# A change to a kernel

A Trainium2 kernel in raw Bass. Each change is traced through the code before it is run; then its result is given, and at the end why.

## The inputs

From the reference program:

~~~python
D_MODEL = 1024
BATCH = 1
SEQ = 1024
DEPTH = 1
HEAD_DIM = 64
MIX_WIDTH = D_MODEL
A_WIDTH = D_MODEL // 4
A_HEADS = A_WIDTH // HEAD_DIM
A_DK = HEAD_DIM
A_DV = HEAD_DIM
B_WIDTH = D_MODEL // 2
B_BLOCKS = B_WIDTH // HEAD_DIM
B_CONV = 4
LRU_C = 8.0
C_WIDTH = MIX_WIDTH - A_WIDTH - B_WIDTH
C_HEADS = C_WIDTH // HEAD_DIM
C_DV = HEAD_DIM
C_DK = C_DV // 2
C_GATE_RANK = 16
C_GATE_NORM = 16.0
CHUNK = 64
D_FF = 2688
FFN_CONV = 3
EPS = 1e-6
F_FLOOR = 1e-20
IN_SIZES = (A_HEADS * A_DK, A_HEADS * A_DK, A_HEADS * A_DV, A_HEADS * A_DV,
            B_WIDTH, B_WIDTH,
            C_HEADS * C_DK, C_HEADS * C_DK, C_WIDTH, C_WIDTH, C_GATE_RANK)
IN_SPLITS = tuple(int(s) for s in np.cumsum(IN_SIZES)[:-1])
IN_COLS = int(sum(IN_SIZES))
DEPTH_2 = 2
D_MIX = D_MODEL
DIFF_HEADS = D_MIX // 256
DIFF_QK_DIM = HEAD_DIM
DIFF_V_DIM = 2 * HEAD_DIM
DSA_HEADS = D_MIX // 256
DSA_DIM = HEAD_DIM
IDX_HEADS = D_MIX // 128
IDX_DIM = HEAD_DIM
FOX_HEADS = D_MIX // 256
def setup_inputs(seed=0):
    out = dict(first_inputs(seed))
    for name, value in second_inputs(seed + 1).items():
        if name != "x":
            out[name + "_2"] = value
    return out
def setup_inputs(seed=0):
    import zlib
    import numpy as np
    out = dict(_drawn_inputs(seed))
    spreads = {}
    factors = {'hgrn_norm': 3.836,
     'rg_b_a': 6.26,
     'rg_b_x': 4.231,
     'gla_b_gate': 4.09,
     'gla_norm': 3.833,
     'b_f_2': 64.0,
     'lam_q1_2': 4.803,
     'lam_k1_2': 7.592,
     'lam_q2_2': 3.426,
     'lam_k2_2': 3.443,
     'g_subln_2': 22.646}
    for name, (base, spread) in spreads.items():
        noise = np.random.default_rng([zlib.crc32(name.encode()), seed]).standard_normal(out[name].shape)
        drawn = base * np.exp(spread * noise) if base else spread * noise
        out[name] = jnp.asarray(drawn.astype(out[name].dtype))
    for name, factor in factors.items():
        out[name] = (out[name] * factor).astype(out[name].dtype)
    return out
~~~

## The kernel

This version passes the check below. Parts that the changes do not touch are left out, as marked.

~~~python
import math
from contextlib import ExitStack
import numpy as np
import concourse.bass as bass
from concourse import mybir
FP32 = mybir.dt.float32
FP32R = mybir.dt.float32r
BF16 = mybir.dt.bfloat16
INT32 = mybir.dt.int32
ACT = mybir.ActivationFunctionType
ALU = mybir.AluOpType
AX = mybir.AxisListType
P = 128
S = 1024
D = 1024
NT = S // P
KT = D // P
HALF = 512
# ... lines 19 to 23 left out
NEG = -1e30
D_FF = 2688
FT = D_FF // P
DEPTH_2 = 2
ALPHA = (2 * DEPTH_2) ** 0.25
IDX_SCALE = 512 ** -0.5
# ... lines 30 to 35 stand in the diff
def _const_columns():
    at = 0
    for name, width in (("ident", P), ("causal", P), ("pick", 4 * P),
                        ("level", 7 * 64), ("heads", 8), ("cos", S), ("sin", S), ("sums", 9 * P)):
        CONST_AT[name] = (at, width)
        at += width
# ... lines 42 to 44 left out
ROPE_AT = CONST_AT["cos"][0]
SUMS_AT = CONST_AT["sums"][0]
def constants():
    c = np.zeros((P, CONST_WIDTH), np.float32)
    def put(name, value):
        at, width = CONST_AT[name]
# ... lines 51 to 57 left out
        block = i // b
        level[:, n, :] = (j[:, None] // (2 * b) == block[None, :]) & (j[:, None] % (2 * b) < b)
    put("level", level.reshape(P, -1))
    heads = np.zeros((P, 4, 2))
    for n, (first, dk) in enumerate(PASS_ROWS):
# ... lines 63 to 71 left out
    cos, sin = np.cos(angle).T, np.sin(angle).T
# ... lines 73 to 86 left out
        self.psum = ctx.enter_context(nc.psum_tensor("psum", [P, 8, HALF], FP32))
        self.sems, self.sem_ctx = [], ctx.enter_context(ExitStack())
    def sem(self, name):
        s = self.sem_ctx.enter_context(self.nc.semaphore(name))
        self.sems.append(s)
        return s
# ... lines 93 to 95 left out
            def _(sp):
                for sem in self.sems[0::5]:
                    sp.sem_clear(sem)
            @block.gpsimd
            def _(pool):
                for sem in self.sems[1::5]:
                    pool.sem_clear(sem)
            @block.scalar
            def _(act):
                for sem in self.sems[2::5]:
                    act.sem_clear(sem)
            @block.vector
            def _(dve):
                for sem in self.sems[3::5]:
                    dve.sem_clear(sem)
            @block.tensor
            def _(pe):
                for sem in self.sems[4::5]:
                    pe.sem_clear(sem)
        self.sem_ctx.close()
        self.sems = []
    def pair(self, n):
        return self.psum[:, 2 * n:2 * n + 2, :].rearrange("p b n -> p (b n)")
class Own:
    def __init__(self, eng, sem, base=0):
        self.eng, self.sem, self.base, self.n = eng, sem, base, 0
# ... lines 122 to 125 left out
    def wait(self, n=None):
        self.eng.wait_ge(self.sem, self.base + (self.n if n is None else n))
    def then(self, instruction):
        self(instruction)
        self.wait()
def sbuf(nc, stack, name, shape, dtype=FP32, side="left"):
    return stack.enter_context(nc.sbuf_tensor(name, shape, dtype, side=side))[(slice(None),) * len(shape)]
SPAN, PLACE = 256, 128
def in_step(nc, stack, name):
    at = (nc.sbuf_base + 31) // 32 * 32
    if (PLACE - at) % SPAN:
        stack.enter_context(nc.sbuf_tensor(f"{name}_step", [P, (PLACE - at) % SPAN], mybir.dt.uint8))
def operand(nc, stack, name, shape):
    in_step(nc, stack, name)
    return sbuf(nc, stack, name, shape, FP32R)
def twin(nc, stack, name, shape):
    at = nc.sbuf_base
    plain = sbuf(nc, stack, name, shape)
    rest = nc.alloc_sbuf_tensor_at(f"{name}_rest", shape, FP32R, offset=at)[(slice(None),) * len(shape)]
# ... lines 145 to 147 left out
def norm_stage(kit, tag, X, XT, ident, gain, bias=None, eps=EPS, keep=False, rest=None,
# ... lines 149 to 153 left out
    gain_in, squares, stats, root, rows, turned, copied, parted, dve_own = (
        kit.sem(f"{tag}_{n}") for n in ("gain_in", "squares", "stats", "root", "rows", "turned", "copied",
                                        "parted", "dve_own"))
    with ExitStack() as mem:
        G = sbuf(nc, mem, f"{tag}_G", [P, D])
        B = sbuf(nc, mem, f"{tag}_B", [P, D]) if layer else None
        H = None if keep else sbuf(nc, mem, f"{tag}_H", [P, 2, D])
# ... lines 161 to 189 left out
            def _(pool):
                if beside is not None:
                    beside(pool)
                if ahead is not None:
                    ahead.part(pool, 0)
# ... lines 195 to 246 left out
            def _(pe):
                for t in range(NT):
                    src = X[:, t, :] if keep else H[:, t % 2, :]
                    pe.wait_ge(rows, t + 1)
                    if t >= 2:
                        pe.wait_ge(copied if rest is None else parted, t - 1)
                    for k in range(KT):
                        last = pe.transpose(kit.pair(t % 2)[:, k * P:(k + 1) * P],
                                            src[:, k * P:(k + 1) * P], ident)
                    last.then_inc(turned, 1)
# ... lines 257 to 259 left out
def three_products(pe, out, a1, a2, b1, b2, start, stop):
    pe.matmul(out, a1, b1, start=start, stop=False)
    pe.matmul(out, a1, b2, start=False, stop=False)
    return pe.matmul(out, a2, b1, start=False, stop=stop)
# ... lines 264 to 267 left out
    w1, w2 = (a.rearrange("p (k m) -> p k m", k=KT) for a in (w1, w2))
    for c in range(2):
        at = slice(c * HALF, (c + 1) * HALF)
# ... lines 271 to 276 left out
        dst, src = slice(32 * to, 32 * to + 32), slice(32 * (to ^ 1), 32 * (to ^ 1) + 32)
# ... lines 278 to 280 left out
    n_pairs, slots, PARTS, turns = 4, place.shape[1], 2, rot.shape[1]
    U = len(ropes)
    w_in = [kit.sem(f"{tag}_w_in{s}") for s in range(slots)]
    swapped = [kit.sem(f"{tag}_swapped{n}") for n in range(turns)]
    (products, taken, dve_own, scaled, rope_in, split, rounded, bank_done, wide_taken, high_done, low_done) = (
        kit.sem(f"{tag}_{n}") for n in ("products", "taken", "dve_own", "scaled", "rope_in", "split", "rounded",
                                        "bank_done", "wide_taken", "high_done", "low_done"))
    with ExitStack() as mem:
        W = place
        W1 = operand(nc, mem, f"{tag}_W1", [P, PARTS, 1024])
        W2 = operand(nc, mem, f"{tag}_W2", [P, PARTS, 1024])
        table = sbuf(nc, mem, f"{tag}_table", [P, 2 * S])
        cos, sin = table[:, 0:S], table[:, S:2 * S]
        with nc.Block() as block:
            @block.sync
            def _(sp):
                for i, (src, width) in enumerate(items):
                    if i >= slots:
                        sp.wait_ge(split, i - slots + 1)
                    sp.dma_start(W[:, i % slots, 0:width], src).then_inc(w_in[i % slots], 16)
                    if i == 0:
                        sp.dma_start(table, rope).then_inc(rope_in, 16)
# ... lines 303 to 326 left out
            def _(act):
                for n in range(U + 1):
                    if n < U:
                        act.wait_ge(scaled, n + 1)
                        if n >= turns:
                            act.wait_ge(taken, n - turns + 1)
                        turn_halves(act, partner[:, n % turns, :], rot[:, n % turns, :], swapped[n % turns])
                    if 0 < n <= len(halves):
                        plain, high, _ = halves[n - 1]
                        act.wait_ge(taken, n)
                        act.activation(high, plain, ACT.Copy).then_inc(high_done, 1)
                for t in range(NT):
                    act.wait_ge(bank_done, t + 1)
                    wide.take(act, kit.psum[:, t, 0:wide.width], t).then_inc(wide_taken, 1)
            @block.gpsimd
            def _(pool):
                for i, (_, width) in enumerate(items):
                    w, w1, w2 = W[:, i % slots, 0:width], W1[:, i % PARTS, 0:width], W2[:, i % PARTS, 0:width]
                    pool.wait_ge(w_in[i % slots], 16 * (i // slots + 1))
                    if i >= PARTS:
                        pool.wait_ge(products, i - PARTS + 1)
                    pool.tensor_copy(w1, w).then_inc(rounded, 1)
                    pool.wait_ge(rounded, i + 1)
                    pool.tensor_tensor(w2, w, w1.bitcast(FP32), ALU.subtract).then_inc(split, 1)
                    if 0 <= i - 3 < len(halves):
                        plain, high, low = halves[i - 3]
                        pool.wait_ge(high_done, i - 2)
                        pool.tensor_tensor(low, plain, high.bitcast(FP32), ALU.subtract).then_inc(low_done, 1)
# ... lines 355 to 377 left out
    PARTS, SLOTS = 2, 2
# ... lines 379 to 381 left out
        self.W, self.W1, self.W2 = (alias(f"mix_W{n}", shape, t, at + i * 2 * S * 4)
                                    for i, (n, t) in enumerate((("", FP32), ("1", FP32R), ("2", FP32R))))
        self.w_in = [kit.sem(f"mix_w_in{s}") for s in range(self.SLOTS)]
        self.split, self.rounded = kit.sem("mix_split"), kit.sem("mix_rounded")
        self.items = [(d["w_in_lr"], KT * 16) if m is None else (d["w_in_feat"][m], S) for m in MIX_ORDER]
# ... lines 387 to 389 left out
        src, width = self.items[i]
# ... lines 391 to 393 left out
        w, w1, w2 = (a[:, i % 2, 0:width] for a in (self.W, self.W1, self.W2))
# ... lines 395 to 400 left out
    NB, N_PAIRS, PARTS, SLOTS = 4, 3, weights.PARTS, weights.SLOTS
    W1, W2, split, items = weights.W1, weights.W2, weights.split, weights.items
    U, CLR_UNIT, ON_ACT = len(MIX_ORDER), 9, 12
    (products, taken_act, taken_dve, bank_done, wide_taken, params, blocks, zeroed, ready, conv, gates,
     sig, decay, root, gelu, done, own_d, own_a, gp_params, low, gp_own, sg, lns, made, low_read, also_in) = (
# ... lines 406 to 409 left out
    dst = ([BX[:, j, 3:3 + S] for j in range(NB)] + [BG[:, j, :] for j in range(NB)]
           + [K[:, 2, :], CLR[:, :], AF[:, 0, :], AF[:, 1, :], Q[:, 2, :], Q[:, 0, :], Q[:, 1, :]])
    rows_of_half = lambda V: V.rearrange("p t n -> p (t n)").rearrange("p (j n) -> p j n", j=NB)
    XC, R = rows_of_half(VA), rows_of_half(VC)
    GI = [AF[:, 0, :], AF[:, 1, :], LF[:, 0, :], LF[:, 1, :]]
    TH = [K[:, 1, :], Q[:, 0, :], Q[:, 1, :], Q[:, 2, :]]
    A = BX[:, :, 3:3 + S]
# ... lines 417 to 454 left out
            def _(pool):
                for i in range(1, len(items)):
                    if i >= PARTS:
                        pool.wait_ge(products, i - PARTS + 1)
                    weights.part(pool, i)
# ... lines 460 to 663 left out
     placed, out_done, out_taken, upd_done, upd_taken, own_d, state_set) = (
# ... lines 665 to 669 left out
    U = 6
    flat = X.rearrange("p t n -> p (t n)")
# ... lines 672 to 701 left out
            def _(sp):
                sp.wait_ge(mixed, U)
                closing.load(sp)
            @block.gpsimd
            def _(pool):
                n = 0
                for v in CLEARED:
                    p, half = v // 2, v % 2
                    if p:
                        pool.wait_ge(out_done, NT * (p - 1) + CH * (half + 1))
                    stale = (slice(64, P), slice(0, 64)), (), (slice(32, 64), slice(64, P)), (slice(0, 32), slice(32, 64))
                    at = slice(CH * half, CH * (half + 1))
                    for h, r in enumerate(stale[p]):
                        if n:
                            pool.wait_ge(cleared, n)
                        pool.memset(QW[r, :, at, h, :], 0.0).then_inc(cleared, 1)
                        n += 1
                pool.wait_ge(cleared, n)
                closing.lows(pool)
# ... lines 721 to 934 left out
                def keys(u):
                    pe.wait_ge(mixed, u + 1)
                    if u == 0:
                        pe.wait_ge(bent, ROUNDS + 2)
                    for n in range(CH):
                        m = CH * (u % 2) + n
                        last = pe.transpose(kit.psum[:, 5, n * P:(n + 1) * P], KL[:, m * P:(m + 1) * P], ident)
                    last.then_inc(kt_done, 1)
# ... lines 943 to 1030 left out
    H = 8
# ... lines 1032 to 1035 left out
     ln_root, normed, ln_turned, copied, parted, own_d) = (kit.sem(f"co_{n}") for n in (
         "gain_in", "gf_in", "ot_in0", "ot_in1", "sq", "sums", "root", "rows", "turned", "ot_high", "ot_low", "w_high", "w_low",
         "products", "added", "squared", "ln_root", "normed", "ln_turned", "copied", "parted", "own_d"))
    flat = H1.rearrange("p k n -> p (k n)")
# ... lines 1040 to 1062 left out
            def _(sp):
                for n, g in enumerate(gains):
                    sp.dma_start(G[:, 256 * n:256 * n + 256], bcast(g)).then_inc(gain_in, 16)
                for t in range(NT):
                    sp.dma_start(X[:, t, :], x_in[t * P:(t + 1) * P, :]).then_inc(x_ready[t], 16)
                for c in range(2):
                    if c:
                        sp.wait_ge(products, NT)
                    to = four(OT_raw[c][1])
                    at = slice(c * HALF, (c + 1) * HALF)
                    sp.dma_start(to[:, 0:2, :], closing.w_view[:, 0:2, at]).then_inc((ot_in0, ot_in1)[c], 16)
                    sp.dma_start(to[:, 2:4, :], closing.w_view[:, 6:8, at]).then_inc((ot_in0, ot_in1)[c], 16)
                sp.dma_start(GF, bcast(gain_ffn)).then_inc(gf_in, 16)
                sp.wait_ge(products, 2 * NT)
                for i in range(ff.RAW):
                    ff.load(sp, 0, i)
            @block.gpsimd
            def _(pool):
                pool.wait_ge(w_high, 1)
                pool.tensor_tensor(b1, r1, piece(0).bitcast(FP32), ALU.subtract).then_inc(w_low, 1)
                for c in range(2):
                    high, low = OT_W[c][0].bitcast(FP32), OT_raw[c][1]
                    pool.wait_ge(w_low, c + 1)
                    pool.wait_ge(w_high, c + 2)
                    pool.tensor_tensor(OT_W[c][1], low, high, ALU.subtract
                                       ).then_inc(w_low, 1)
                for i in range(ff.SLOTS):
                    ff.part(pool, 0, i)
# ... lines 1091 to 1220 left out
    GROUP, RAW, SLOTS = 7, 4, 2
# ... lines 1222 to 1224 left out
        raw, parts, room = [P, self.RAW, KT * P], [P, self.SLOTS, KT * P], [P, self.GROUP, S]
        part_bytes, room_bytes = self.SLOTS * KT * P * 4, self.GROUP * S * 4
        self.W, self.W_low = (alias(n, raw, t, at_raw) for n, t in (("ffn_W", FP32), ("ffn_W_low", FP32R)))
# ... lines 1228 to 1235 left out
        self.W1 = alias("ffn_W1", parts, FP32R, at_parts)
        self.W2 = alias("ffn_W2", parts, FP32R, at_parts + part_bytes)
        self.PR2 = alias("ffn_PR2", room, FP32R, at_parts + 2 * part_bytes)
        self.end = at_parts + 2 * part_bytes + room_bytes
        self.w_in = [kit.sem(f"ffn_w_in{s}") for s in range(self.RAW)]
        self.split, self.rounded, self.begun = kit.sem("ffn_split"), kit.sem("ffn_rounded"), kit.sem("ffn_begun")
# ... lines 1242 to 1252 left out
        w, w1, w2 = (a[:, i % n, 0:self.width(i)] for a, n in ((self.W, self.RAW), (self.W1, self.SLOTS), (self.W2, self.SLOTS)))
# ... lines 1254 to 1258 left out
def ffn_stage(kit, ff, XT, REST, X, d, ident, XD):
    GROUP, GROUPS, RAW, SLOTS, ITEMS = ff.GROUP, ff.GROUPS, ff.RAW, ff.SLOTS, ff.ITEMS
    W, W_low, W1, W2, PR1, PR2, G, Y = ff.W, ff.W_low, ff.W1, ff.W2, ff.PR1, ff.PR2, ff.G, ff.Y
    nc = kit.nc
    w_in, split, rounded = ff.w_in, ff.split, ff.rounded
    width = ff.width
    params, padded, used, banks, gate_out, conv, gelu, val_out, parts, added, own_d = (
        kit.sem(f"ffn_{n}") for n in ("params", "padded", "used", "banks", "gate_out", "conv", "gelu", "val_out", "parts",
                                      "added", "own_d"))
# ... lines 1268 to 1271 left out
    late_in, gain_in, late_high, late_low, closed, finals, squared, root, normed, turned, copied, parted, stored = (
        kit.sem(f"ffn_{n}") for n in ("late_in", "gain_in", "late_high", "late_low", "closed", "finals", "squared", "root",
                                      "normed", "turned", "copied", "parted", "stored"))
    with ExitStack() as mem:
# ... lines 1276 to 1284 left out
        with nc.Block() as block:
# ... lines 1286 to 1334 left out
            def _(pe):
# ... lines 1336 to 1387 left out
                for t in range(NT):
# ... lines 1389 to 1393 left out
                    for j in range(GROUP):
                        if t == 0:
                            pe.wait_ge(late_low, j + 1)
                        _, high, low = late(j)
# ... lines 1398 to 1495 left out
def first_block(kit, ctx, residual, XD, half_size, C, d):
# ... lines 1497 to 1502 left out
        pool.tensor_copy(causalb, C("causal")).then_inc(set_once, 1)
    kit.free_at = nc.sbuf_base
# ... lines 1505 to 1511 left out
    with ExitStack() as mem:
        X = sbuf(nc, mem, "X_in", [P, NT, D])
        norm_stage(kit, "mixnorm", X, H1, ident, d["norm_mix"], rest=H2, load=d["x"], beside=halve, ahead=weights)
    mix = ExitStack()
    with mix:
        at_raw = nc.sbuf_base
        BG_low = alias("BG_low", [P, 4, S], FP32R, nc.sbuf_base)
        BG = sbuf(nc, mix, "BG", [P, 4, S])
        shared = nc.sbuf_base
        BX = sbuf(nc, mix, "BX", [P, 4, 3 + S])
        OM, OM_rounded = (alias(n, [P, NT, 512], dtype, shared) for n, dtype in (("OM", FP32), ("OM_rounded", FP32R)))
        in_step(nc, mix, "VA")
        VA = sbuf(nc, mix, "VA", [P, NT, 512])
        VA_rounded = alias("VA_rounded", [P, NT, 512], FP32R, nc.sbuf_base - NT * 512 * 4)
        VC = sbuf(nc, mix, "VC", [P, NT, 512])
# ... lines 1527 to 1536 left out
        level, heads = tables[:, 0:7 * 64], tables[:, 7 * 64:7 * 64 + 8]
# ... lines 1538 to 1547 left out
        gla_stage(kit, Q, K, LF, VA, VC, OM, F1, F2, LFT, ident, level, heads,
# ... lines 1549 to 1551 left out
        with gla:
            sbuf(nc, gla, "held", [P, 12 * HALF + 5 * S])
            X = sbuf(nc, residual, "X", [P, NT, D], side="right")
            closing_stage(kit, closing, OM, OM_rounded, VA_rounded, (d["hgrn_norm"], d["gla_norm"]), X, d["x"], H1, H2, F1,
                          GF, d["norm_ffn"], ident, ff)
    ffn_stage(kit, ff, H1, H2, X, d, ident, XD)
    return H1, H2
# ... lines 1559 to 1599 stand in the diff
                for t in range(NT):
                    n = P * (t + 1)
# ... lines 1602 to 1608 stand in the diff
                                                           ALU.mult, ALU.add)
                        else:
                            ins = dve.tensor_scalar(out, R[:, j % SLOTS, 0:n], VS[:, t, 64 + h:65 + h], None,
                                                    ALU.mult)
                        ins.then_inc(added, 1)
                    dve.wait_ge(added, (t + 1) * H)
                    own.then(dve.tensor_reduce(AM[:, t:t + 1], out, AX.X, ALU.max, apply_absolute_value=True))
                    dve.tensor_tensor(out[:, t * P:n], out[:, t * P:n], causal, ALU.add).then_inc(done, 1)
                dve.wait_ge(done, NT)
class TopK:
    ON_ACT = (2, 4, 6)
    ON_DVE = (3, 5, 7)
    def __init__(self, kit, mem, IS, AM, MB, B, R, causal):
        nc = kit.nc
        self.IS, self.AM, self.MB, self.B, self.R, self.causal = IS, AM, MB, B, R, causal
        self.own_d, self.act_mid, self.act_count = (kit.sem(f"tk_{n}") for n in ("own_d", "act_mid", "act_count"))
        N = 3
        small = lambda n, shape, dtype=FP32: sbuf(nc, mem, f"tk_{n}", shape, dtype)
        self.last, self.left = (small(n, [P, N]) for n in ("last", "left"))
        self.mid, self.cnt, self.keep, self.lo, self.hi = (
            small(n, [P, 2 * N]) for n in ("mid", "cnt", "keep", "lo", "hi"))
        self.need, self.low = (kit.psum[:, 7, 8 * n:8 * n + 2 * N] for n in range(2))
        self.steps, self.top = small("steps", [P, BISECTIONS]), small("top", [P, 1])
        self.one = small("one", [P, 1], BF16)
        self.rounds = 0
    def keys(self, t):
        return slice(keys_at(t), keys_at(t) + P * (t + 1))
    def count_on_act(self, act, upto):
        for i in range(self.rounds, min(upto, BISECTIONS)):
            act.wait_ge(self.act_mid, i + 1)
            for n, t in enumerate(self.ON_ACT):
                last = act.activation(self.MB[:, self.keys(t)], self.IS[:, self.keys(t)], ACT.Sign,
                                      scale=-1.0, bias=self.mid[:, 3 + n:4 + n], accum_out=self.cnt[:, 3 + n:4 + n])
            last.then_inc(self.act_count, 1)
        self.rounds = max(self.rounds, upto)
    def search(self, dve):
        MB, IS, AM = self.MB, self.IS, self.AM
        N = 3
        T0 = TOPK // P
        own = Own(dve, self.own_d)
        hi, mid, keep, steps, top = self.hi, self.mid, self.keep, self.steps, self.top
        low, lo = self.low, self.lo
# ... lines 1651 to 1664 left out
        for t in range(T0):
            own(dve.tensor_copy(MB[:, keys_at(t) + t * P:keys_at(t) + (t + 1) * P], self.causal))
        for i in range(BISECTIONS):
            dve.tensor_scalar(mid, low, steps[:, i:i + 1], None, ALU.add).then_inc(self.act_mid, 1)
            dve.wait_ge(self.act_mid, i + 1)
            for n, t in enumerate(self.ON_DVE):
                own(dve.tensor_scalar(MB[:, self.keys(t)], IS[:, self.keys(t)], mid[:, n:n + 1], 0.0,
                                      ALU.is_lt, ALU.add, accum_out=self.cnt[:, n:n + 1]))
            dve.wait_ge(self.act_count, i + 1)
            own.wait()
            own.then(dve.tensor_tensor(keep, self.cnt, self.need, ALU.is_le))
            own.then(dve.scalar_tensor_tensor(low, keep, steps[:, i:i + 1], low, ALU.mult, ALU.add))
        own.then(dve.tensor_copy(lo, low))
        own.then(dve.tensor_scalar(mid, lo, -1.0, None, ALU.mult))
        own.then(dve.tensor_tensor(mid, mid, lo, ALU.max))
# ... lines 1680 to 1713 stand in the diff
    swapped = [kit.sem(f"tk_swapped{n}") for n in range(TURNS)]
    kept = [kit.sem(f"tk_kept{n}") for n in range(2)]
    put = [kit.sem(f"tk_put{n}") for n in range(RING)]
    (rounded, split, products, copied, rope_in, scaled, added, dve_own, bank_done, wide_taken) = (
        kit.sem(f"tk_{n}") for n in ("rounded", "split", "products", "copied", "rope_in", "scaled", "added",
                                     "dve_own", "bank_done", "wide_taken"))
    with ExitStack() as mem:
        W = sbuf(nc, mem, "tk_W", [P, SLOTS, 1024])
        W1 = operand(nc, mem, "tk_W1", [P, PARTS, 1024])
        W2 = operand(nc, mem, "tk_W2", [P, PARTS, 1024])
        table = sbuf(nc, mem, "tk_table", [P, 2 * S])
        cos, sin = table[:, 0:S], table[:, S:2 * S]
        with nc.Block() as block:
            @block.sync
            def _(sp):
                for i, (src, width) in enumerate(items):
                    if i >= SLOTS:
                        sp.wait_ge(split, i - SLOTS + 1)
                    sp.dma_start(W[:, i % SLOTS, 0:width], src).then_inc(w_in[i % SLOTS], 16)
                    if i == SLOTS:
                        sp.dma_start(table, rope).then_inc(rope_in, 16)
            @block.gpsimd
            def _(pool):
                for i, (_, width) in enumerate(items):
                    w, w1, w2 = W[:, i % SLOTS, 0:width], W1[:, i % PARTS, 0:width], W2[:, i % PARTS, 0:width]
                    pool.wait_ge(w_in[i % SLOTS], 16 * (i // SLOTS + 1))
                    if i >= PARTS:
                        pool.wait_ge(products, i - PARTS + 1)
                    pool.tensor_copy(w1, w).then_inc(rounded, 1)
                    pool.wait_ge(rounded, i + 1)
                    pool.tensor_tensor(w2, w, w1.bitcast(FP32), ALU.subtract).then_inc(split, 1)
# ... lines 1745 to 1770 left out
            def _(act):
                for u in range(COPIED):
# ... lines 1773 to 1777 left out
                    if u < FOX:
                        act.activation(staged[u % 2], out, ACT.Copy, scale=fox[u]).then_inc(copied, 1)
                        to = FQD[:, u, :]
                    else:
                        act.activation(staged[u % 2], out, ACT.Silu).then_inc(copied, 1)
                        to = GATE[:, u - FOX, :]
                    act.wait_ge(copied, u + 1)
                    act.dma_start(to, staged[u % 2]).then_inc(kept[u % 2], 16)
                topk.count_on_act(act, BISECTIONS)
                for n in range(ROPES + 1):
                    if n < ROPES:
                        act.wait_ge(scaled, n + 1)
                        if n >= TURNS:
                            act.wait_ge(added, n - TURNS + 1)
                        turn_halves(act, partner[:, n % TURNS, :], rot[:, n % TURNS, :], swapped[n % TURNS])
                    if n:
                        act.wait_ge(added, n)
                        act.dma_start(DQD[:, n - 1, :], staged[(n - 1) % RING]).then_inc(put[(n - 1) % RING], 16)
                for n, t in enumerate(WIDE_ORDER):
                    act.wait_ge(bank_done, n + 1)
                    act.activation(DV[:, t, :], kit.psum[:, t, :], ACT.Copy).then_inc(wide_taken, 1)
                for n, sem in enumerate(put):
                    act.wait_ge(sem, 16 * len(range(n, ROPES, RING)))
# ... lines 1801 to 1814 stand in the diff
                    out = kit.pair((COPIED + n) % n_pairs)
                    scale = QK_SCALE if n < ROPES // 2 else 1.0
                    if n >= RING:
                        dve.wait_ge(put[n % RING], 16 * (n // RING))
                    own(dve.scalar_tensor_tensor(staged[n % RING], out, scale, cos, ALU.mult, ALU.mult))
                    if n >= TURNS:
                        dve.wait_ge(swapped[n % TURNS], 64 * (n // TURNS))
                    dve.scalar_tensor_tensor(rot[:, n % TURNS, :], out, scale, sin, ALU.mult, ALU.mult
                                             ).then_inc(scaled, 1)
# ... lines 1824 to 1829 stand in the diff
        e = min(n, c + HALF)
        for step, (a, b) in enumerate(((0, 0), (0, 1), (1, 0))):
            for m in range(2):
                pe.matmul(at(m)[:, c:e], qs[a][64 * m:64 * m + 64, :], ks[b][64 * m:64 * m + 64, c:e],
                          start=step == 0, stop=step == 2 and e < n and not more)
def score_bank(kit, j, m, n):
    return kit.pair(m)[:, 0:n] if n > HALF else kit.psum[:, 2 * m + j % 2, 0:n]
def blocks_of(jobs):
    groups = []
    for i, t in enumerate(jobs):
        for b in range(0, t + 1, 4):
            groups.append((i, b, min(t + 1, b + 4)))
    return groups
def attend_stage(kit, tag, q, k, v, O, out_at, room, ident, identb, mask, masked_all, decay=None, beside=None,
# ... lines 1844 to 1847 left out
    RING = 4
    rows = [t for t, p in jobs for m in range(2)]
    groups = blocks_of(rows)
    scored, greatest, exped, turned, taken_a, taken_v, summed, out, own_d, aside = (
        kit.sem(f"{tag}_{n}") for n in ("scored", "greatest", "exped", "turned", "taken_a", "taken_v",
                                        "summed", "out", "own_d", "aside"))
# ... lines 1854 to 1869 left out
            def _(sp):
                if load is not None:
                    load(sp)
            @block.gpsimd
            def _(pool):
                if beside is not None:
                    beside(pool, aside)
# ... lines 1877 to 1994 left out
def diff_stage(kit, tag, heads, Q, K, v, O, identb, causalb, ident, minus_lam):
# ... lines 1996 to 1998 left out
    RING, LAG = 3, 2
# ... lines 2000 to 2314 left out
            def _(pool):
                def weights(c):
                    pool.wait_ge(w_high, 2 * c + 1)
                    pool.tensor_tensor(w_part(W2, c, 0), w_part(W, c, 0), w_part(W1, c, 0).bitcast(FP32), ALU.subtract
                                       ).then_inc(w_low_pool, 1)
                def mix(t):
                    pool.wait_ge(mix_high, t + 1)
                    pool.tensor_tensor(XM2[:, t % 2], XM[:, t % 2], XM1[:, t % 2].bitcast(FP32), ALU.subtract
                                       ).then_inc(mix_low, 1)
                weights(0)
                mix(0)
                weights(1)
                for t in range(1, NT):
                    mix(t)
# ... lines 2329 to 2436 left out
def layer(kit, l, XD, XT, REST, DQ, C, LAM, OM, GATE, FQD, DQD, half_size, d):
    nc = kit.nc
    ident, causal = C("ident"), C("causal")
    identb, causalb = half_size
    rope = d["constants"][:, ROPE_AT:ROPE_AT + 2 * S]
    w_feat, w_tok = d["w2_feat"][l], d["w2_tok"][l]
    ends = ExitStack()
    flat = OM.rearrange("p h n -> p (h n)")
    slots_of = lambda c, e: flat[:, c * S:e * S].rearrange("p (s n) -> p s n", n=S)
# ... lines 2446 to 2449 left out
    VS = sbuf(nc, early, "VS", [P, NT, 332])
    FB = sbuf(nc, early, "FB", [P, S], BF16)
    pickb = sbuf(nc, early, "pickb", [P, 4, P], BF16)
    pick = C("pick").rearrange("p (h n) -> p h n", h=4)
    prepare = Prepare(kit, early, l, LAM, VS, FB, ident, d)
    AM = sbuf(nc, early, "AM", [P, NT])
    MB = sbuf(nc, early, "MB", [P, KEYS], BF16)
    index = ExitStack()
    IQ = sbuf(nc, index, "IQ", [P, 5, S])
    items = [(w_feat[m], S) for m in range(8)]
    items += rows_of(w_tok, 0, 332)
    dst = [SQ[:, j, :] for j in range(3)] + [IQ[:, j, :] for j in range(5)]
    ropes = [(dst[m], QK_SCALE if m < 2 else IDX_SCALE if 3 <= m < 7 else 1.0) for m in range(8)]
    wide = Wide(332, lambda act, bank, t: act.activation(VS[:, t, :], bank, ACT.Copy))
    product_stage(kit, "pa", XT, REST, items, ropes, rope, place=slots_of(0, 6), partner=slots_of(6, 8),
# ... lines 2465 to 2478 stand in the diff
    FQ, FQ_rest = twin(nc, gates, "FQ", [P, 4, S])
    FQ_high = sbuf(nc, gates, "FQ_high", [P, 4, S], FP32R)
    fq_in, dq_in = kit.sem("fq_in"), kit.sem("dq_in")
    prepared = ExitStack()
    prepare.room(prepared, OS[:, :, 256:HALF])
    def load_queries(sp):
        sp.dma_start(FQ, FQD).then_inc(fq_in, 16)
        sp.dma_start(DQ, DQD).then_inc(dq_in, 16)
    def split_queries(pool, done):
        pool.memset(FB, 0.0).then_inc(prepare.zeroed, 1)
        pool.tensor_copy(pickb, pick).then_inc(prepare.picked, 1)
        pool.wait_ge(fq_in, 16)
        for j in range(4):
            pool.tensor_copy(FQ_high[:, j, :], FQ[:, j, :]).then_inc(done, 1)
            pool.wait_ge(done, 2 * j + 1)
            pool.tensor_tensor(FQ_rest[:, j, :], FQ[:, j, :], FQ_high[:, j, :].bitcast(FP32), ALU.subtract
                               ).then_inc(done, 1)
# ... lines 2496 to 2517 left out
def second_block(kit, residual, XD, XT, REST, half_size, C, d):
    nc = kit.nc
    with ExitStack() as mem:
        LAM = sbuf(nc, mem, "LAM", [P, 2])
        OM = sbuf(nc, mem, "OM2", [P, 2, NT * HALF])
        GATE, FQD, DQD = (nc.dram_tensor(n, (P, m, S), FP32).ap() for n, m in (("GATE", KT), ("FQD", 4), ("DQD", 8)))
# ... lines 2524 to 2541 left out
            def _(sp):
                sp.dma_start(CONST[:, :], d["constants"][:, 0:FIRST_AT]).then_inc(loaded, 16)
                sp.wait_ge(loaded, 16)
# ... lines 2545 to 2596 left out
~~~

## The check

Each version is built for the chip and then run in the instruction-level simulator with its race detector on. The run must end, and the outputs must be finite and agree with the reference within bounds. A version can fail by a data race, a semaphore race, a deadlock, NaN or inf, wrong values, a read of memory that it has not written, or a refusal by the build. The simulator fills memory that was never written with NaN and refuses most reads of bytes that still belong to an earlier tile.

## Change 1, to the kernel above

~~~diff
--- before.py
+++ after.py
@@ -30,6 +30,7 @@
 TOPK = 256
 BISECTIONS = 32
 QK_SCALE = 64 ** -0.5
+GATES_BESIDE = 3
 LEVELS = [64, 32, 16, 8, 4, 2, 1]
 PASS_ROWS = [(0, 64), (0, 64), (0, 32), (64, 32)]
 CONST_AT = {}
@@ -1559,41 +1560,91 @@
 def keys_at(t):
     return P * t * (t + 1) // 2
 KEYS = keys_at(NT)
-def index_stage(kit, IQ, VS, IS, AM, causal, prepare):
+def index_stage(kit, IQ, VS, IS, AM, causal, prepare, XT, rest, items, staged, GATE, first):
     nc = kit.nc
-    scored, bent, added, done, own_d = (kit.sem(f"ix_{n}") for n in ("scored", "bent", "added", "done", "own_d"))
-    H = 8
-    SLOTS = 4
+    H, SLOTS, PAIRS, PARTS, UNIT_PAIR, CHUNKS = 8, 4, 3, 2, 3, 2 * KT
+    U = len(items)
+    (scored, bent, added, done, own_d, rounded, split, products, copied) = (
+        kit.sem(f"ix_{n}") for n in ("scored", "bent", "added", "done", "own_d", "rounded", "split", "products",
+                                     "copied"))
+    w_in = [kit.sem(f"ix_w_in{s}") for s in range(PARTS)]
+    kept = [kit.sem(f"ix_kept{n}") for n in range(2)]
+    steps = [(t, h, c) for t in range(NT) for h in range(0, H, 2) for c in range(0, P * (t + 1), HALF)]
+    end_of = lambda t, c: min(P * (t + 1), c + HALF)
+    heads = [(t, h) for t in range(NT) for h in range(H)]
+    bent_by = [2 * max(s for s, (tt, hh, _) in enumerate(steps) if (tt, hh) == (t, h - h % 2)) + h % 2 + 1
+               for t, h in heads]
+    share = [end_of(t, c) - c for t, h, c in steps[:-4]]
+    upto = [min(CHUNKS * U, CHUNKS * U * sum(share[:s + 1]) // sum(share)) for s in range(len(steps))]
+    last_step = [[s for s in range(len(steps)) if upto[s] >= CHUNKS * (u + 1)][0] for u in range(U)]
     with ExitStack() as mem:
         R = sbuf(nc, mem, "ix_R", [P, SLOTS, S])
+        W = sbuf(nc, mem, "ix_W", [P, PARTS, 1024])
+        W1 = operand(nc, mem, "ix_W1", [P, PARTS, 1024])
+        W2 = operand(nc, mem, "ix_W2", [P, PARTS, 1024])
         with nc.Block() as block:
             @block.sync
             def _(sp):
+                for i, src in enumerate(items):
+                    if i >= PARTS:
+                        sp.wait_ge(split, i - PARTS + 1)
+                    sp.dma_start(W[:, i % PARTS, :], src).then_inc(w_in[i % PARTS], 16)
                 prepare.load(sp)
+            @block.gpsimd
+            def _(pool):
+                for i in range(U):
+                    w, w1, w2 = (a[:, i % PARTS, :] for a in (W, W1, W2))
+                    pool.wait_ge(w_in[i % PARTS], 16 * (i // PARTS + 1))
+                    if i >= PARTS:
+                        pool.wait_ge(products, i - PARTS + 1)
+                    pool.tensor_copy(w1, w).then_inc(rounded, 1)
+                    pool.wait_ge(rounded, i + 1)
+                    pool.tensor_tensor(w2, w, w1.bitcast(FP32), ALU.subtract).then_inc(split, 1)
             @block.tensor
             def _(pe):
-                for t in range(NT):
-                    n = P * (t + 1)
-                    for h in range(0, H, 2):
-                        j = t * H + h
-                        if j >= SLOTS:
-                            pe.wait_ge(bent, j + 1 - SLOTS + 1)
-                        for c in range(0, n, HALF):
-                            e = min(n, c + HALF)
-                            for m in range(2):
-                                rows = slice(64 * m, 64 * m + 64)
-                                last = pe.matmul(kit.pair((j + m) % SLOTS)[:, c:e], IQ[rows, h // 2, t * P:(t + 1) * P],
-                                                 IQ[rows, 4, c:e], start=True, stop=True)
-                                if e == n:
-                                    last.then_inc(scored, 1)
+                def chunk(n):
+                    u, c, k = n // CHUNKS, n % CHUNKS // KT, n % KT
+                    if n % CHUNKS == 0:
+                        pe.wait_ge(split, u + 1)
+                        if u:
+                            pe.wait_ge(copied, u)
+                    w1, w2 = (a[:, u % PARTS, k * P:(k + 1) * P] for a in (W1, W2))
+                    at = slice(c * HALF, (c + 1) * HALF)
+                    last = three_products(pe, kit.pair(UNIT_PAIR)[:, at], w1, w2, XT[:, k, at], rest[:, k, at],
+                                          k == 0, k == KT - 1)
+                    if n % CHUNKS == CHUNKS - 1:
+                        last.then_inc(products, 1)
+                for s, (t, h, c) in enumerate(steps):
+                    e = end_of(t, c)
+                    if s >= PAIRS:
+                        pe.wait_ge(bent, 2 * (s - PAIRS) + 2)
+                    for m in range(2):
+                        rows = slice(64 * m, 64 * m + 64)
+                        pe.matmul(kit.psum[:, 2 * (s % PAIRS) + m, 0:e - c], IQ[rows, h // 2, t * P:(t + 1) * P],
+                                  IQ[rows, 4, c:e], start=True, stop=True).then_inc(scored, 1)
+                    for n in range(upto[s - 1] if s else 0, upto[s]):
+                        chunk(n)
             @block.scalar
             def _(act):
-                for j in range(NT * H):
-                    n = P * (j // H + 1)
-                    act.wait_ge(scored, j + 1)
-                    if j >= SLOTS:
-                        act.wait_ge(added, j - SLOTS + 1)
-                    act.activation(R[:, j % SLOTS, 0:n], kit.pair(j % SLOTS)[:, 0:n], ACT.Relu).then_inc(bent, 1)
+                for s, (t, h, c) in enumerate(steps):
+                    e = end_of(t, c)
+                    for m in range(2):
+                        j = t * H + h + m
+                        act.wait_ge(scored, 2 * s + m + 1)
+                        if j >= SLOTS:
+                            act.wait_ge(added, j - SLOTS + 1)
+                        act.activation(R[:, j % SLOTS, c:e], kit.psum[:, 2 * (s % PAIRS) + m, 0:e - c], ACT.Relu
+                                       ).then_inc(bent, 1)
+                    for u in range(U):
+                        if s == last_step[u] + 1:
+                            act.wait_ge(products, u + 1)
+                            if u >= 2:
+                                act.wait_ge(kept[u % 2], 16 * (u // 2))
+                            act.activation(staged[u % 2], kit.pair(UNIT_PAIR), ACT.Silu).then_inc(copied, 1)
+                            act.wait_ge(copied, u + 1)
+                            act.dma_start(GATE[:, first + u, :], staged[u % 2]).then_inc(kept[u % 2], 16)
+                for n, sem in enumerate(kept):
+                    act.wait_ge(sem, 16 * len(range(n, U, 2)))
             @block.vector
             def _(dve):
                 own = Own(dve, own_d)
@@ -1602,7 +1653,7 @@
                     out = IS[:, keys_at(t):keys_at(t) + n]
                     for h in range(H):
                         j = t * H + h
-                        dve.wait_ge(bent, j + 1)
+                        dve.wait_ge(bent, bent_by[j])
                         if h:
                             dve.wait_ge(added, j)
                             ins = dve.scalar_tensor_tensor(out, R[:, j % SLOTS, 0:n], VS[:, t, 64 + h:65 + h], out,
@@ -1680,34 +1731,33 @@
         own(dve.tensor_scalar(hi, lo, steps[:, BISECTIONS - 1:BISECTIONS], None, ALU.add))
         own.then(dve.scalar_tensor_tensor(mid, mid, 2.0 ** -24 * (1.0 + 2.0 ** -10), lo, ALU.mult, ALU.add))
         own.then(dve.tensor_tensor(hi, hi, mid, ALU.max))
-        self.own, self.T0 = own, T0
-    def select(self, dve):
-        MB, IS, own, T0, N = self.MB, self.IS, self.own, self.T0, 3
+        self.own = own
+    def select(self, dve, t):
+        MB, IS, own, N = self.MB, self.IS, self.own, 3
         lo, hi = self.lo, self.hi
         A = MB[:, keys_at(NT - 1):KEYS]
         B, R, last, left = self.B, self.R, self.last, self.left
-        for t in range(T0, NT):
-            n = P * (t + 1)
-            on_act = t in self.ON_ACT
-            m = (self.ON_ACT if on_act else self.ON_DVE).index(t)
-            low, high = (a[:, N * on_act:N * on_act + N] for a in (lo, hi))
-            s = IS[:, self.keys(t)]
-            own(dve.tensor_scalar(A[:, 0:n], s, high[:, m:m + 1], 0.0, ALU.is_gt if on_act else ALU.is_ge, ALU.add,
-                                  accum_out=last[:, m:m + 1]))
-            own.wait()
-            own(dve.tensor_scalar(left[:, m:m + 1], last[:, m:m + 1], -1.0, float(TOPK), ALU.mult, ALU.add))
-            own.then(dve.scalar_tensor_tensor(B[:, 0:n], s, low[:, m:m + 1], A[:, 0:n], ALU.is_ge, ALU.subtract))
-            own.then(dve.tensor_tensor_scan(R[:, 0:n], self.one.to_broadcast([P, n]), B[:, 0:n], 0.0,
-                                            ALU.mult, ALU.add))
-            own.then(dve.scalar_tensor_tensor(B[:, 0:n], R[:, 0:n], left[:, m:m + 1], B[:, 0:n],
-                                              ALU.is_le, ALU.mult))
-            own.then(dve.tensor_tensor(A[:, 0:n], A[:, 0:n], B[:, 0:n], ALU.add))
-            own.then(dve.tensor_scalar(MB[:, self.keys(t)], A[:, 0:n], 1.0, -NEG, ALU.subtract, ALU.mult))
+        n = P * (t + 1)
+        on_act = t in self.ON_ACT
+        m = (self.ON_ACT if on_act else self.ON_DVE).index(t)
+        low, high = (a[:, N * on_act:N * on_act + N] for a in (lo, hi))
+        s = IS[:, self.keys(t)]
+        own(dve.tensor_scalar(A[:, 0:n], s, high[:, m:m + 1], 0.0, ALU.is_gt if on_act else ALU.is_ge, ALU.add,
+                              accum_out=last[:, m:m + 1]))
+        own.wait()
+        own(dve.tensor_scalar(left[:, m:m + 1], last[:, m:m + 1], -1.0, float(TOPK), ALU.mult, ALU.add))
+        own.then(dve.scalar_tensor_tensor(B[:, 0:n], s, low[:, m:m + 1], A[:, 0:n], ALU.is_ge, ALU.subtract))
+        own.then(dve.tensor_tensor_scan(R[:, 0:n], self.one.to_broadcast([P, n]), B[:, 0:n], 0.0,
+                                        ALU.mult, ALU.add))
+        own.then(dve.scalar_tensor_tensor(B[:, 0:n], R[:, 0:n], left[:, m:m + 1], B[:, 0:n],
+                                          ALU.is_le, ALU.mult))
+        own.then(dve.tensor_tensor(A[:, 0:n], A[:, 0:n], B[:, 0:n], ALU.add))
+        own.then(dve.tensor_scalar(MB[:, self.keys(t)], A[:, 0:n], 1.0, -NEG, ALU.subtract, ALU.mult))
 def search_stage(kit, XT, rest, items, topk, staged, partner, rot, fox, GATE, FQD, rope, DQD, DV):
     nc = kit.nc
     n_pairs, SLOTS, PARTS, RING, TURNS = 3, 2, 2, len(staged), 2
     WIDE_ORDER = (4, 5, 6, 7, 0, 1, 2, 3)
-    FOX, GATES, ROPES = len(fox), KT, 8
+    FOX, GATES, ROPES = len(fox), KT - GATES_BESIDE, 8
     COPIED = FOX + GATES
     U = COPIED + ROPES
     w_in = [kit.sem(f"tk_w_in{s}") for s in range(SLOTS)]
@@ -1801,14 +1851,13 @@
             @block.vector
             def _(dve):
                 topk.search(dve)
-                topk.select(dve)
                 own = Own(dve, dve_own)
                 def add_partner(n):
                     dve.wait_ge(swapped[n % TURNS], 64 * (n // TURNS + 1))
                     dst = staged[n % RING]
                     dve.tensor_tensor(dst, dst, partner[:, n % TURNS, :], ALU.add).then_inc(added, 1)
                 for n in range(2):
-                    dve.wait_ge(kept[n], 16 * (COPIED // 2))
+                    dve.wait_ge(kept[n], 16 * len(range(n, COPIED, 2)))
                 dve.wait_ge(rope_in, 16)
                 for n in range(ROPES):
                     dve.wait_ge(products, COPIED + n + 1)
@@ -1824,6 +1873,8 @@
                     own.wait()
                     if n:
                         add_partner(n - 1)
+                    if n < NT - TOPK // P:
+                        topk.select(dve, TOPK // P + n)
                 add_partner(ROPES - 1)
 def pair_scores(pe, at, qs, ks, n, more):
     for c in range(0, n, HALF):
@@ -2465,14 +2516,15 @@
                   rot=MB[:, 0:4 * S].bitcast(FP32).rearrange("p (a n) -> p a n", a=2),
                   halves=[(SQ[:, m, :], SQ_high[:, m, :], SQ_rest[:, m, :]) for m in range(3)], wide=wide)
     IS = flat[:, 0:KEYS]
-    index_stage(kit, IQ, VS, IS, AM, causal, prepare)
+    room = flat[:, KEYS:]
+    staged = [room[:, n * S:(n + 1) * S] for n in range(3)]
+    index_stage(kit, IQ, VS, IS, AM, causal, prepare, XT, REST, [w_feat[12 + m] for m in range(KT - GATES_BESIDE, KT)],
+                staged, GATE, KT - GATES_BESIDE)
     index.close()
     DV = ends.enter_context(nc.sbuf_tensor("DV", [P, NT, 512], FP32, side="right"))[:, :, :]
     with ExitStack() as mem:
-        room = flat[:, KEYS:]
-        staged = [room[:, n * S:(n + 1) * S] for n in range(3)]
         topk = TopK(kit, mem, IS, AM, MB, room[:, 3 * S:3 * S + S // 2].bitcast(BF16), room[:, 2 * S:3 * S], causal)
-        items = [(w_feat[8 + m], S) for m in range(4 + KT)] + [(w_feat[20 + m], S) for m in range(8)]
+        items = [(w_feat[8 + m], S) for m in range(4 + KT - GATES_BESIDE)] + [(w_feat[20 + m], S) for m in range(8)]
         items += rows_of(w_tok, 332, 844)
         search_stage(kit, XT, REST, items, topk, staged, slots_of(0, 2), slots_of(2, 4), [QK_SCALE] * 2 + [1.0] * 2, GATE, FQD, rope, DQD, DV)
     gates = ExitStack()
~~~

### Trace

1. The diff in order.
 - `GATES_BESIDE = 3`: a new constant.
 - `index_stage` signature and setup: new semaphores `ix_rounded`, `ix_split`, `ix_products`, `ix_copied`, `ix_w_in*`, `ix_kept*`; new lists `steps`, `bent_by`, `share`, `upto`, `last_step`; new buffers `ix_W`, `ix_W1`, `ix_W2`.
 - sync and gpsimd: load and split three weight items.
 - tensor: scores go to banks `2 * (s % PAIRS) + m`, that is 0 to 5; `chunk` accumulates gate products in pair 3, banks 6 and 7.
 - scalar: Relu per step, and a Silu of pair 3 into `staged`, then a DMA to GATE.
 - vector: waits `bent_by[j]`.
 - `TopK.select` becomes per tile `t`.
 - `search_stage`: GATES is 5, the `kept` wait is by count, and `select` is called inside the rope loop.
 - `layer`: `room` and `staged` move up, and the items shrink.

2. Weight path. Sync loads items 0 and 1; item 2 waits `split >= 1`. Pool item 2 waits `w_in[0] >= 32` and `products >= 1`, so W1 and W2 slot 0 are free once unit 0's last matmul has completed. `products` fires on chunk 15. PE `chunk(0)` waits `split >= 1`. Each name is written by Pool or DMA before it is read. `w1.bitcast(FP32)` and `subtract` on Pool are over SBUF only. This part is ordered.

3. Score ring. Step s writes banks 2(s%3) and 2(s%3)+1. For s = 3 PE waits `bent >= 2`, which is both Relus of step 0. The last, s = 47, waits `bent >= 90`, which is step 44. Each bank holds at most 512 fp32. Act waits `scored >= 2 * s + m + 1`, and the matmuls raise it in issue order, since the Trainium skill's TensorE page has MATMULs complete in program order. Banks 6 and 7 are apart from 0 to 5. This closes.

4. R slots and `bent_by`. Head j uses slot j%4, and Act waits `added >= j - 3`, which is head j-4 done. For t = 4, h = 0, the steps are s = 16 and 17, so `bent_by[32]` = 35 and `bent_by[33]` = 36: both column chunks are then in R. DVE does not run ahead of a chunk. For the last head `bent_by` = 2*47 + 1 + 1 = 96, equal to the total of `bent`. Closed.

5. Question: can the interleaved gate chunks make PE wait on Act while Act waits on PE? The constants are KT = 8, CHUNKS = 16, U = 3, so 48 chunks. `steps`: t = 0..3 gives 4 each (s = 0..15); t = 4..7 gives 8 each (s = 16..47). Widths in units of 128: t0 1, t1 2, t2 3, t3 4, then (4,1), (4,2), (4,3), (4,4) per head pair. Without the last four steps the sum is 144 - 16 = 128, so `upto[s]` = floor(48·cum/128) = floor(3·cum/8).

6. Cumulative sums: s = 3: 4; s = 7: 12; s = 11: 24; s = 15: 40; s = 16: 44; s = 17: 45; s = 18: 49; s = 23: 60; s = 31: 84; s = 32: 88; s = 33: 91; s = 39: 112; s = 43: 128.
 `upto`: s = 15: 15; s = 16: 16; s = 17: 16; s = 18: 18; s = 31: 31; s = 32: 33; s = 33: 34; s = 43: 48.
 Hence `last_step` = [16, 32, 43].

7. First boundary. Unit 0 ends exactly at step 16 (`upto[16]` = 16). Chunk 16 is issued at s = 18 and does `pe.wait_ge(copied, 1)`. Act makes that copy at `s == last_step[u] + 1` = 17, after taking the scores of step 17, which PE has issued before s = 18. No cycle here.

8. Second boundary. At s = 32 PE issues its two score matmuls and then `for n in range(upto[s - 1] if s else 0, upto[s])` = range(31, 33): chunks 31 and 32. Chunk 31 finishes unit 1 and raises `products` to 2. Chunk 32 has u = 2 and `n % CHUNKS == 0`, so it does `pe.wait_ge(split, 3)` and `pe.wait_ge(copied, 2)`.

9. Who raises `copied` to 2? Only Act's Silu of unit 1, under `if s == last_step[u] + 1`, so at s = 33, and it stands after the m loop of that step. That m loop first does `act.wait_ge(scored, 2 * s + m + 1)` = 67. At that time PE has issued steps 0 to 32, so `scored` is 66. The increment to 67 comes from step 33's first matmul, which is behind chunk 32's wait in PE's own program. PE waits for `copied` 2, and Act waits for `scored` 67. No other line raises either semaphore. The cycle is closed and does not depend on timing.

10. Recheck of the count: 88·128·48 // (128·128) = 33, integer division, so `upto[32]` is 33 and not 32. At s = 31 it is 84·3/8 = 31.5, giving 31, so `last_step[1]` is indeed 32. The finding stands.

11. DVE side: DVE waits on `bent` for the head at s = 33 and starves as well; Pool has already finished item 2, needing only `products >= 1` of PE, and sync goes on to `prepare.load`. None of them can release PE.

12. Select inside the rope loop. `TopK.R` is `room[:, 2 * S:3 * S]`, which is also `staged[2]`. At n = 2 DVE writes rope output to `staged[2]`; `add_partner(2)` comes only at n = 3, yet `topk.select(dve, 4)` at n = 2 writes R through `tensor_tensor_scan`. That overwrites the query in `staged[2]`, and at n = 3 a select also runs beside Act's DMA out of that slot. This is a second fault, in a later stage than the hang.

13. `kept` count: COPIED is 4 + 5 = 9, so `16 * len(range(n, 9, 2))` gives 80 and 64, matching the DMAs for u even and odd. `GATE[:, 5 + u, :]` fills 5, 6 and 7, so all eight rows are written. Index-stage space grows by 24 KiB plus alignment; the total cannot be formed from the printed lines.

14. Weighing: the wait cycle between PE at step 32 and Act at step 33 is certain on every schedule and sits in `index_stage`, before `search_stage`, where the overwrite of `staged[2]` would show. The forecast is that the run stops in the index stage with PE waiting on `ix_copied` and Act on `ix_scored`.

Verdict before the run: it deadlocks (chance of passing: 3 in 100).

### Result

The version deadlocked.

~~~text
DeadlockException: Deadlock detected!
simulate(): machine quiescent with 43 timeline(s) still parked — deadlock:
  core 0 I-10236: parked on SemWait { wait: SyncWait { sync_type: semaphore, id: 218, ant_name: Some("ix_copied"), wait_mode: sem_ge_imm, wait_value: Some(2), wait_reg: None }, receive_overhead_ns: 29 }
  core 0 I-10530: parked on SemWait { wait: SyncWait { sync_type: semaphore, id: 226, ant_name: Some("ix_scored"), wait_mode: sem_ge_imm, wait_value: Some(67), wait_reg: None }, 
~~~

## Trying a fix

Steps 8 and 9: I-10236 is PE at `ix_copied` 2, I-10530 Act at `ix_scored` 67. Act must copy at `last_step[u]`. Step 12's overwrite stands too; besides, `rot` and `partner` cover `flat[:, 0:4 * S]`, inside `IS`, so every `select` must precede the rope loop.

~~~diff
--- before.py
+++ after.py
@@ -1637,5 +1637,5 @@
                                        ).then_inc(bent, 1)
                     for u in range(U):
-                        if s == last_step[u] + 1:
+                        if s == last_step[u]:
                             act.wait_ge(products, u + 1)
                             if u >= 2:
@@ -1852,4 +1852,6 @@
             def _(dve):
                 topk.search(dve)
+                for t in range(TOPK // P, NT):
+                    topk.select(dve, t)
                 own = Own(dve, dve_own)
                 def add_partner(n):
@@ -1874,6 +1876,4 @@
                     if n:
                         add_partner(n - 1)
-                    if n < NT - TOPK // P:
-                        topk.select(dve, TOPK // P + n)
                 add_partner(ROPES - 1)
 def pair_scores(pe, at, qs, ks, n, more):
~~~

At step 32 PE issues scores 65 and 66, then chunk 31; Act needs only those before copying unit 1, so chunk 32 can start. Steps 16 and 43 close alike. All six selections finish before rotary data enters `IS` or `staged[2]`, as in the passing order. No space is added. The left-out PE lines of `search_stage` are the risk: U is now 17, although COPIED 9 keeps the bank phase modulo 3. Chance of passing: 86 in 100.

The patched version passed the check.

The run confirms that the patched version ends and agrees with the reference; it was not run on a chip. Moving Act's copy cures the cycle without a new wait and keeps the gate products beside the scores. The selects leave the rope loop, so that overlap is given up. "every `select` must precede the rope loop" is too strong: separate buffers for `partner`, `rot` and the third staging slot would do too. "Act must copy at `last_step[u]`" is too strong as well: with Act's copy left at step 33, PE could hold chunk 32 back until it has issued the scores of step 33. No run tested the select hunks alone, and the bank-phase remark guesses at left-out lines.

## Why change 1 failed

The rule is in the code: a wait must not stand ahead, in one engine's program, of the increment that its releaser needs first. Before the change the index stage had no gate chunks, and its PE waited on `bent` alone. No timing enters, so a chip would hang too (not run); the Trainium skill's page on debugging hangs names unsatisfiable semaphore waits as a usual cause.

The trace in hindsight. The forecast was right, and step 9 decided it, on the counts of steps 6 and 8.

The second fault of step 12 is real in the code, though no run showed it: the hang came first, and the patch moved the selects before the patched version ran.

The trace missed a related overlap: `slots_of(0, 2)` and `slots_of(2, 4)` are columns 0 to 4095 of `flat`, while `IS` is columns 0 to 4607. In the failing version the selects still read `IS` after the rope loop has begun to write there. Step 11's `prepare.load` rests on left-out lines.

To carry over. When work is interleaved into another engine's step loop by a proportional count, compute the count at each unit boundary, and check that a unit's first wait stands after every step its releaser must consume first. When a reader moves into a later loop, check which buffers that loop already reuses.
